# A change to a kernel

A Trainium2 kernel in raw Bass for eight cores. Each change is traced through the code before it is run; then its result is given, and at the end why.

## The inputs

From the reference program:

~~~python
D_MODEL = 2048
BATCH = 4
SEQ = 4096
DEPTH = 2
GRID_W = 64
CTX_LEN = 256
HEAD_DIM = 128
AXIS_DIM = HEAD_DIM // 2
ATT_Q_HEADS = 12
ATT_KV_HEADS = 4
ATT_GROUPS = ATT_Q_HEADS // ATT_KV_HEADS
ATT_WIDTH = ATT_Q_HEADS * HEAD_DIM
KV_WIDTH = ATT_KV_HEADS * HEAD_DIM
AUX_WIDTH = D_MODEL - ATT_WIDTH
AUX_GROUPS = 4
AUX_GROUP_DIM = AUX_WIDTH // AUX_GROUPS
CONV_WIDTH = 3
POOL_WINDOWS = (2, 4, 8, 16)
WINDOW = 128
Q_BLOCK = 128
BAND = Q_BLOCK + 2 * WINDOW
ROPE_THETA = 10000.0
FFN_HIDDEN = -(-8 * D_MODEL // (3 * 256)) * 256
N_MOD = 6
EPS = 1e-6
NEG_INF = -1e30
ATT_SCALE = HEAD_DIM ** -0.5
IN_WIDTHS_AB = (ATT_WIDTH, KV_WIDTH, KV_WIDTH, AUX_WIDTH, AUX_WIDTH, AUX_WIDTH)
IN_WIDTHS_CD = (ATT_WIDTH, KV_WIDTH, KV_WIDTH, AUX_WIDTH)
kernel_name = "hybrid_prefix_dit_block"
def setup_inputs(seed: int = 0) -> dict:
    key = jax.random.key(seed)
    keys = iter(jax.random.split(key, 64))
    f32 = jnp.float32
    def nrm(shape, scale):
        return jax.random.normal(next(keys), shape, f32) * scale
    def gain(n):
        return jnp.ones((n,), f32) + nrm((n,), 0.02)
    d_in_ab = sum(IN_WIDTHS_AB)
    d_in_cd = sum(IN_WIDTHS_CD)
    inp = {}
    inp['x'] = nrm((BATCH, SEQ, D_MODEL), 1.0)
    inp['c'] = nrm((BATCH, D_MODEL), 1.0)
    inp['ctx'] = nrm((BATCH, CTX_LEN, D_MODEL), 1.0)
    inp['c_ctx'] = nrm((D_MODEL,), 1.0)
    inp['l0_norm1_g'] = gain(D_MODEL)
    inp['l0_w_mod'] = nrm((D_MODEL, N_MOD * D_MODEL), 0.5 * D_MODEL ** -0.5)
    inp['l0_b_mod'] = nrm((N_MOD * D_MODEL,), 0.02)
    inp['l0_w_in'] = nrm((D_MODEL, d_in_ab), D_MODEL ** -0.5)
    inp['l0_q_norm_g'] = gain(HEAD_DIM)
    inp['l0_k_norm_g'] = gain(HEAD_DIM)
    inp['l0_conv_w'] = nrm((CONV_WIDTH, AUX_WIDTH), CONV_WIDTH ** -0.5)
    inp['l0_w_out'] = nrm((D_MODEL, D_MODEL), D_MODEL ** -0.5)
    inp['l0_norm2_g'] = gain(D_MODEL)
    inp['l0_w_gate'] = nrm((D_MODEL, FFN_HIDDEN), D_MODEL ** -0.5)
    inp['l0_w_up'] = nrm((D_MODEL, FFN_HIDDEN), D_MODEL ** -0.5)
    inp['l0_w_down'] = nrm((FFN_HIDDEN, D_MODEL), FFN_HIDDEN ** -0.5)
    inp['l1_norm1_g'] = gain(D_MODEL)
    inp['l1_w_mod'] = nrm((D_MODEL, N_MOD * D_MODEL), 0.5 * D_MODEL ** -0.5)
    inp['l1_b_mod'] = nrm((N_MOD * D_MODEL,), 0.02)
    inp['l1_w_in'] = nrm((D_MODEL, d_in_cd), D_MODEL ** -0.5)
    inp['l1_q_norm_g'] = gain(HEAD_DIM)
    inp['l1_k_norm_g'] = gain(HEAD_DIM)
    inp['l1_sink'] = nrm((ATT_Q_HEADS,), 0.5)
    inp['l1_pool_w'] = nrm((AUX_GROUPS, AUX_GROUP_DIM, AUX_GROUP_DIM), AUX_GROUP_DIM ** -0.5)
    inp['l1_pool_scale'] = gain(AUX_WIDTH)
    inp['l1_w_out'] = nrm((D_MODEL, D_MODEL), D_MODEL ** -0.5)
    inp['l1_norm2_g'] = gain(D_MODEL)
    inp['l1_w_gate'] = nrm((D_MODEL, FFN_HIDDEN), D_MODEL ** -0.5)
    inp['l1_w_up'] = nrm((D_MODEL, FFN_HIDDEN), D_MODEL ** -0.5)
    inp['l1_w_down'] = nrm((FFN_HIDDEN, D_MODEL), FFN_HIDDEN ** -0.5)
    inp['final_norm_g'] = gain(D_MODEL)
    return inp
~~~

## The kernel

This version passes the check below. Parts that the changes do not touch are left out, as marked.

~~~python
# ... lines 1 to 3 stand in the diff
import concourse.mybir as mybir
from concourse.bass_utils import run_bass_kernel_spmd
F32 = mybir.dt.float32
BF16 = mybir.dt.bfloat16
AF = mybir.ActivationFunctionType
ALU = mybir.AluOpType
D = 2048
KD = 16
S = 4096
LC = 256
HD = 128
NQH = 12
NKV = 4
FF = 5632
EPS = 1e-6
ATT_SCALE = HD ** -0.5
NOWN = 2176
NT = NOWN + LC
NALL = S + LC
NKT = NALL // 128
XBLK = [(0, 512), (512, 512), (1024, 512), (1536, 512), (2048, 384),
        (2432, 512), (2944, 512), (3456, 512), (3968, 384)]
XPAD = [512, 512, 512, 512, 388, 512, 512, 512, 384]
QBLK = XBLK[:5]
# ... lines 28 to 37 left out
V_CONV = _o + 16
# ... lines 39 to 41 left out
V_SEL = _o + 76
# ... lines 43 to 49 left out
class Slot:
    __slots__ = ("name", "w", "rs", "const", "lo", "hi", "over", "wt", "ws")
    def __init__(self, name):
# ... lines 53 to 56 left out
        self.lo = self.hi = None
        self.over = []
        self.wt = -1
        self.ws = None
class Sched:
    def __init__(self, nc):
        self.nc = nc
        self.q = {e: [] for e in ("pe", "act", "dve", "pool", "sp")}
        self.esem = {e: nc.alloc_semaphore("es_" + e) for e in ("pe", "act", "dve")}
        self.ecnt = {e: 0 for e in self.esem}
        self.waited = {e: {} for e in self.q}
# ... lines 68 to 72 left out
    def _wait(self, eng, tok):
# ... lines 74 to 79 left out
        if self.waited[eng].get(k, 0) >= val:
            return
        self.waited[eng][k] = val
        self.q[eng].append(("wait", sem, val))
    def _deps(self, eng, reads, writes):
        for s in reads:
            for o in s.over:
                assert o.wt <= s.wt, ("stale read", s.name, o.name)
            self._wait(eng, s.w)
            if s.ws:
                for tok in s.ws.values():
                    self._wait(eng, tok)
        for s in writes:
            if s.ws is not None:
# ... lines 94 to 98 left out
    def _mark(self, tok, reads, writes):
# ... lines 100 to 104 left out
        for s in writes:
            if s.ws is not None:
                s.ws[id(sem)] = tok
# ... lines 108 to 111 left out
    def late(self, q, out, in_, key, reads, writes, n=24):
        if not self.plan:
            self.held.append((self.nop + n, (q, out, in_, key, reads, writes)))
# ... lines 115 to 131 left out
    def op(self, eng, fn, reads=(), writes=()):
        if self.plan:
            return
        self.nop += 1
        self._flush(reads, writes)
        self._deps(eng, reads, writes)
        self.ecnt[eng] += 1
        tok = (self.esem[eng], self.ecnt[eng])
        self.q[eng].append(("op", fn, self.esem[eng]))
        self._mark(tok, reads, writes)
    def dma(self, q, out, in_, key, reads=(), writes=()):
# ... lines 143 to 146 left out
    def _dma(self, q, out, in_, key, reads=(), writes=()):
        if key not in self.dsem:
            self.dsem[key] = [self.nc.alloc_semaphore("ds_" + key), 0]
# ... lines 150 to 156 left out
    def finish(self):
        while self.held:
            self._dma(*self.held.popleft()[1])
        for o in self.esem:
            if self.ecnt[o] > 0:
                self._wait("sp", (self.esem[o], self.ecnt[o]))
        for ent in self.dsem.values():
            if ent[1]:
                self._wait("sp", (ent[0], ent[1]))
# ... lines 166 to 192 left out
class Side:
# ... lines 194 to 196 left out
    def add(self, gen):
        self.q.append(gen)
# ... lines 199 to 206 left out
    def drain(self):
        while self.step():
            pass
    def weave(self, main, rate, start=0.0):
        self.credit = -start
        for w in main:
            self.credit += rate * (1.0 if w is None else w)
# ... lines 214 to 219 left out
def build_program():
    nc = bass.Bass("TRN2", target_bir_lowering=False)
    sc = Sched(nc)
# ... lines 223 to 237 left out
    waux = din("w_aux", [4, 6, 128, 1024])
# ... lines 239 to 244 left out
    aux_d = dscr("aux", [4, 128, NT], BF16)
    u_d = dscr("ud", [128, 17, 512], BF16)
    hT_d = dscr("hT", [KD, 128, NT], F32)
    hn_d = dscr("hn", [KD, 128, NT], BF16)
    xn_d = dscr("xn1", [KD, 128, NT], BF16)
    wo_d = dscr("wo1", [4, 128, 8192], BF16)
    ARENA = 53208
    arena = nc.alloc_sbuf_tensor("arena", [128, ARENA], F32)
    slots = []
    class Region:
        def __init__(self, at):
            self.at = at
        def take(self, name, words, parts=1):
            at = self.at
            self.at += words * parts
            assert self.at <= ARENA, (name, self.at)
            ss = []
            for i in range(parts):
                s = Slot(f"{name}{i}")
                s.lo, s.hi = at + i * words, at + (i + 1) * words
                for o in slots:
                    if o.lo < s.hi and s.lo < o.hi:
                        s.over.append(o)
                        o.over.append(s)
                ss.append(s)
            slots.extend(ss)
            return arena[:, at:at + words * parts], ss
    def bf(ap):
        return ap.bitcast(BF16)
    def v3(ap, a):
        return ap.rearrange("p (a b) -> p a b", a=a)
    R = Region(0)
    cb, (s_cb,) = R.take("cb", NCB // 2)
    cb = bf(cb)
    vecs, (s_vecs,) = R.take("vecs", NV)
    dvc, (s_dvc,) = R.take("dvc", 36)
    dvm, s_dvm = R.take("dvm", 32, 12)
    scvp, (s_scvp,) = R.take("scvp", 256)
    scvp = v3(bf(scvp), 16)
    mst, (s_mst,) = R.take("mst", 512)
    one32, (s_one32,) = R.take("one32", 128)
    NRING = 3
    ringa, s_ring = R.take("ring", 4096, NRING)
    ring = [bf(ringa[:, 4096 * i:4096 * (i + 1)]) for i in range(NRING)]
    s_quad = [[[[Slot(f"quad{i}{w}{a}{b}") for b in range(2)] for a in range(2)] for w in range(2)]
              for i in range(NRING)]
    BASE = R.at
    R = Region(BASE)
    xnA, s_xnA = [], []
    for b in range(5):
        a, (s_,) = R.take(f"xnA{b}", 16 * XPAD[b] // 2)
        xnA.append(v3(bf(a), 16))
        s_xnA.append(s_)
    p1 = R.at
    XG, s_XG = R.take("XG", 1024, 9)
    XG = [XG[:, 1024 * i:1024 * (i + 1)] for i in range(9)]
    p2 = R.at
    R2 = Region(p1)
    csA, s_csA = R2.take("csA", NT, 2)
    p3 = R2.at
    zb, (s_zall,) = R2.take("zb", 2440)
    gcS, s_gcS = R2.take("gcS", 512, 2)
# ... lines 307 to 312 stand in the diff
            a, s = R.take(pre + nm, w, k)
            o[nm] = [a[:, w * i:w * (i + 1)] for i in range(k)]
            if h:
                o[nm] = [bf(x) for x in o[nm]]
            o["s_" + nm] = s
        return o
    RA = Region(p2)
    TA = tset(RA, (("ko", 2, 256, 1), ("vb", 2, 256, 1), ("rs", 1, 512, 0), ("ta", 2, 512, 0), ("sqn", 5, 256, 1),
                   ("cs1", 4, 512, 0), ("tr", 1, 512, 0), ("tk", 2, 512, 0), ("t5", 1, 512, 0), ("sqh", 2, 256, 1),
                   ("kn", 2, 256, 1)))
    TX = tset(Region(p2 + 1024), (("tr", 1, 512, 0), ("tk", 1, 512, 0), ("ko", 2, 256, 1), ("kn", 1, 256, 1)), "x")
    TQ = {k: TA[k] + TX.get(k, []) for k in TA}
    TK = dict(TA, tk=TA["tk"] + [mst], s_tk=TA["s_tk"] + [s_mst])
    SQ = [list(TA["sqn"]), list(TA["s_sqn"])]
    at_ta = p2 + 256 * 4 + 512
    for i in range(4):
        a, s = Region(at_ta + 256 * i).take(f"sqx{i}", 256)
        SQ[0].append(bf(a))
        SQ[1] += s
    assert s[0].hi == at_ta + 1024 and TA["s_ta"][0].lo == at_ta and TA["s_ta"][1].hi == at_ta + 1024
    def place(off, name, words, parts=1, half=False):
        a, s = Region(BASE + off).take(name, words, parts)
        o = [a[:, words * i:words * (i + 1)] for i in range(parts)]
        return ([bf(x) for x in o] if half else o), s
    assert p1 - BASE == 19488 and p3 - BASE == 24352 and p2 - BASE == 28704
# ... lines 338 to 341 left out
    for i, off in ((0, 29216), (1, 4352)):
        a, s_qa[i] = Region(BASE + off).take(f"qa{i}_", 256, 16)
        qa[i] = v3(bf(a), 16)
    hnst, s_hnst = place(8448, "hnst", 1024, 2, True)
    hnst = [v3(x, 4) for x in hnst]
    a, s_Xb = Region(BASE + 10496).take("Xb", 512, 16)
    Xb = v3(a, 16)
    TBs = tset(Region(BASE + 24352), (("tA", 2, 512, 0), ("rs", 1, 512, 0), ("ta", 2, 512, 0), ("sq", 2, 512, 0),
# ... lines 350 to 355 left out
    a, s_Pw = Region(BASE + 33312).take("Pw", 256, 10)
    Pw = [bf(a[:, 1280 * i:1280 * (i + 1)]) for i in range(2)]
# ... lines 358 to 371 left out
    class FSet:
        def __init__(self, pre, T, hn, X, aT, S, tmp, hb, sqf):
            self.T, H = T, T // 2
            self.H = H
            def many(nm, w, offs, half=False):
                o, ss = [], []
                for i, off in enumerate(offs):
                    (x,), (y,) = place(off, f"{pre}{nm}{i}_", w, 1, half)
# ... lines 380 to 444 left out
    banks = [pairs[i // 2][:, (i % 2) * 512:(i % 2 + 1) * 512] for i in range(8)]
    s_bank = [Slot(f"bank{i}") for i in range(8)]
    s_dram = {}
    def sd(name):
        if name not in s_dram:
            s_dram[name] = Slot("d_" + name)
            s_dram[name].ws = {}
        return s_dram[name]
    class WStream:
# ... lines 454 to 473 left out
        def take(self, src, reads=()):
            if sc.plan:
                self.items.append((src, reads))
                return 0
            u = self.used
            self.used += 1
            self.pump()
            assert u < self.loaded, "ring too short for what is held"
            return self.slot.pop(u)
        def release(self, i):
            if sc.plan:
                return
            self.free.append(i)
            self.pump()
    ws = WStream()
    def w16(u, n=512):
        return ring[u][:, 0:16 * n].rearrange("p (k n) -> p k n", k=16)
    ones = cb[:, C_ONES:C_ONES + 128]
    rotm = cb[:, C_ROT:C_ROT + 128]
    def vcol(c, n=1):
        return vecs[:, c:c + n]
# ... lines 495 to 502 left out
    def mm(e, out, lhsT, rhs, start, stop):
        return e.matmul(out, lhsT=lhsT, rhs=rhs, start=start, stop=stop)
    def mod_gen(l, p, bk=7):
        for t in range(4):
            u = ws.take(W[l]["mod"][4 * p + t])
            wt = w16(u)
            wb = banks[bk]
            def f1(e, wt=wt, wb=wb):
                for kk in range(4):
                    for g in range(4):
                        k = 4 * kk + g
                        ins = mm(e, wb[32 * g:32 * g + 32, :], scvp[:, k, :], wt[:, k, :], kk == 0, kk == 3)
# ... lines 515 to 520 left out
            def f2(e, wb=wb):
                for cc in range(4):
                    ins = mm(e, wb[:, 2 * cc:2 * cc + 2], mst[:, 128 * cc:128 * cc + 128], vcol(V_SEL, 2), True, True)
# ... lines 524 to 569 left out
        for (lo, hi, j) in segs:
# ... lines 571 to 573 left out
    def apply2(l, pb_, c, segs, ta, s_ta, dst, s_dst, eng="act"):
        for (lo, hi, j) in segs:
# ... lines 576 to 619 left out
    def head_item(u, cc, T, src, s_src, c0, n, gcol, cs, s_cs, store, first=False, last=False, wsrc=None, post=None):
# ... lines 621 to 627 left out
        ko, s_ko = ix(T, "ko", h)
        t5, s_t5 = ix(T, "t5", h)
        def proj():
            pbk.append(next_bank())
            pb = pbk[0]
            if first:
                u[0] = ws.take(wsrc)
            wt = w16(u[0])
            def f(e):
                for k in range(KD):
                    ins = mm(e, banks[pb][:, 0:n], wt[:, k, cc * 128:cc * 128 + 128], src[:, k, c0:c0 + n],
                             k == 0, k == KD - 1)
                return ins
# ... lines 641 to 643 left out
        def s1():
            pb = pbk[0]
# ... lines 646 to 656 left out
        def s2b():
            pb = pbk[0]
# ... lines 659 to 679 left out
    def tok_item(u, T, src, s_src, c0, store, first=False, last=False, wsrc=None, post=None):
        v = vcount[0]
        vcount[0] += 1
        bk = []
        vb, s_vb = ix(T, "vb", v)
        def proj():
# ... lines 686 to 688 left out
            wt = w16(u[0])
            def f(e):
                for k in range(KD):
                    ins = mm(e, banks[bk[0]][:, :], src[:, k, c0:c0 + 128], wt[:, k, :], k == 0, k == KD - 1)
                return ins
# ... lines 694 to 721 left out
    def norm0_gen(i):
# ... lines 723 to 733 left out
        if i == 0:
            for c in range(KD):
                src, ss = xc(c)
                apply1(0, 1, c, segs0(b), src, ss, TA["rs"][0], TA["s_rs"][0], src, ss)
            for t in range(4):
                yield
                for c in range(4 * t, 4 * t + 4):
                    apply2(0, 0, c, segs0(b), *xc(c), xnA[tgt][:, c, :], s_xnA[tgt])
# ... lines 742 to 745 left out
        for c in range(KD + 1):
            if c < KD:
                src, ss = xc(c)
                apply1(0, 1, c, segs0(b), src, ss, TA["rs"][0], TA["s_rs"][0], *ix(TA, "ta", c))
            if c > 0:
                apply2(0, 0, c - 1, segs0(b), *ix(TA, "ta", c - 1), xnA[tgt][:, c - 1, :], s_xnA[tgt])
# ... lines 752 to 756 left out
    def load_csA():
        for t in range(2):
            sc.dma("sp", csA[:, NT * t:NT * (t + 1)], rope[t, :, 0:NT], key=f"csA{t}", writes=[s_csA[t]])
    def stage_a0(side):
# ... lines 761 to 776 left out
        for i, b in enumerate(order0):
            a, n = XBLK[b]
            tgt = i if b > 4 else b
            def pre(i=i):
                side.drain()
# ... lines 782 to 788 left out
            for h in range(NKV):
                it = head_item(uk, h, TK, xnA[tgt], [s_xnA[tgt]], 0, n, DC_QG + 1,
                               (cs[0][:, 0:n], cs[1][:, 0:n]), s_cs,
                               (kT_d[0][h, :, a:a + n], sd(f"kT0_{h}_{b}")),
# ... lines 793 to 798 left out
            for t in range(nt):
                vi.append(tok_item(uv, TA, xnA[tgt], [s_xnA[tgt]], t * 128, vstore(0, a // 128 + t),
# ... lines 801 to 803 left out
        side.drain()
        items = []
        for t in range(3):
            u = [0]
            for hh in range(4):
                for b in range(5):
                    a, n = QBLK[b]
                    h = 4 * t + hh
                    items.append(head_item(u, hh, TQ, xnA[b], [s_xnA[b]], 0, n, DC_QG,
                                           (csA[:, a:a + n], csA[:, NT + a:NT + a + n]), s_csA,
                                           (q_d[0][h, :, a:a + n], sd(f"q0_{b}")),
                                           first=(hh == 0 and b == 0), last=(hh == 3 and b == 4),
                                           wsrc=W[0]["win"][t]))
        nq = len(items)
        conv_items(items)
        for t in range(4):
            def keep(t=t):
                u = ws.take(W[1]["wout"][t])
                sc.dma("sp", wo_d[t], ring[u], key="wo1", reads=[s_ring[u]], writes=[sd(f"wo{t}")])
                ws.release(u)
            items[(12, 32, 52, nq + 7)[t]]["pre"] = keep
        items[nq + 6]["pre"] = lambda: stage_b0(side, 0)
# ... lines 826 to 838 stand in the diff
                    u[0] = ws.take(waux[c])
                    if c == 0:
                        sc.op("dve", lambda e: e.memset(zb[:, :], 0.0), writes=[s_zall])
                wt = w16(u[0], 384)
                o = (1, 2, 0)[which - 1] * 128 if which else 0
                def g(e):
                    for k in range(KD):
                        ins = mm(e, banks[bk[0]][:, 0:n], wt[:, k, o:o + 128], xnA[b][:, k, 0:n], k == 0, k == KD - 1)
                    return ins
                sc.op("pe", g, reads=[s_ring[u[0]], s_xnA[b]], writes=[s_bank[bk[0]]])
                if last:
# ... lines 850 to 856 stand in the diff
                gi = b % 2
                def A1():
                    sc.op("act", lambda e: e.activation(out=gcS[gi][:, 0:n], in_=banks[bk[0]][:, 0:n], func=AF.Copy),
                          reads=[s_bank[bk[0]]], writes=[s_gcS[gi]])
                items.append(dict(proj=f, s1=A1))
                f2, bk2, n2 = aproj(c, 2, b, False, False)
                def A2():
                    for (lo, hi, zc) in zcols(b):
                        sc.op("dve", lambda e, lo=lo, hi=hi, zc=zc: e.tensor_tensor(
                            out=zb[:, zc:zc + hi - lo], in0=banks[bk2[0]][:, lo:hi], in1=gcS[gi][:, lo:hi], op=ALU.mult),
# ... lines 867 to 899 stand in the diff
        i = 0
        while i < len(flat):
            g = [flat[i]]
            if gs == 2 and i + 1 < len(flat) and units[flat[i + 1][0]]["N"] == units[flat[i][0]]["N"]:
                g.append(flat[i + 1])
            groups.append(g)
            i += len(g)
        NG = len(groups)
        LA = len(S) // gs - 1
        LP = 1 if gs == 2 else 2
        first_g, last_g = {}, {}
        for gi, g in enumerate(groups):
            for ui, ti in g:
                first_g.setdefault(ui, gi)
                last_g[ui] = gi
# ... lines 915 to 922 left out
        cnt = [0, 0, 0]
        def nxt(k, bufs, sl):
            b = cnt[k] % len(bufs)
            cnt[k] += 1
# ... lines 927 to 968 left out
        def qk(gi):
            for k, (ui, ti) in enumerate(groups[gi]):
                un = units[ui]
                n = un["N"]
                out = banks[sb(gi, k)][:, 0:n]
                if un.get("a"):
                    out = out.rearrange("p (a b) -> p a b", a=un["a"])
                sc.op("pe", lambda e, un=un, ti=ti, out=out: mm(e, out, un["tiles"][ti][0], un["q"], True, True),
                      reads=un["kvs"] + un["qs"], writes=[s_bank[sb(gi, k)]])
# ... lines 978 to 994 left out
        def pv(gi):
            for k, (ui, ti) in enumerate(groups[gi]):
                un = units[ui]
                n = un["N"]
                ob = O[ui % 2]
                sc.op("pe", lambda e, un=un, ti=ti, k=k, n=n, ob=ob: mm(
                    e, banks[ob][:, 0:n], un["tiles"][ti][1], P(gi, k, n), ti == 0, ti == len(un["tiles"]) - 1),
                    reads=un["kvs"] + [s_P[gi % 4]], writes=[s_bank[ob]])
# ... lines 1003 to 1011 left out
        def fin(ui):
            un = units[ui]
# ... lines 1014 to 1037 left out
        for ui, un in enumerate(units):
# ... lines 1039 to 1064 left out
    def band_gen(units, S, O, DB):
        NU, LA = len(units), len(S) - 1
        def qk(si):
            un = units[si // 5]
            bk = S[si % len(S)]
            def f(e):
                for (k, lo, hi) in un["qk"][si % 5]:
                    ins = mm(e, banks[bk][:, lo:hi], k, un["q"][:, lo:hi], True, True)
                return ins
# ... lines 1074 to 1102 left out
        def pv(h, j):
            un = units[h]
# ... lines 1105 to 1107 left out
            def f(e):
                for (v, lo, hi) in un["pv"][k]:
                    ins = e.matmul(banks[ob][:, lo:hi], lhsT=v, rhs=p[:, lo:hi], start=j == 0, stop=j == 4,
                                   skip_group_check=True)
                return ins
# ... lines 1113 to 1121 left out
        def out(h):
            un = units[h]
# ... lines 1124 to 1128 left out
        for h, un in enumerate(units):
# ... lines 1130 to 1158 left out
    def load_qa(l, p, part=None):
        b = ORD[l][p]
        a, n = QBLK[b]
        i = (p + l) % 2
        qrd = [sd(f"q0_{b}")] if l == 0 else [sd(f"q1x_{t}_{si}") for t in range(2) for si, (x, y) in enumerate(SPL0[t])
                                              if a < TB[t][0] + y and TB[t][0] + x < a + n]
        for t in range(3 if part != 1 else 0):
            sc.dma("sp", qa[i][:, 4 * t:4 * t + 4, 0:n], q_d[l][4 * t:4 * t + 4, :, a:a + n].rearrange("h p n -> p h n"),
                   key=f"qa{i}{t}", reads=qrd, writes=s_qa[i][4 * t:4 * t + 4])
        if l == 0 and part != 0:
            sc.dma("sp", qa[i][:, 12:16, 0:n], aux_d[:, :, a:a + n].rearrange("h p n -> p h n"),
                   key=f"qa{i}3", reads=[sd(f"aux_{b}")], writes=s_qa[i][12:16])
# ... lines 1171 to 1173 left out
    def load_Xb(l, p, only=None):
        b = ORD[l][p]
        a, n = QBLK[b]
        for g in range(4) if only is None else (only,):
            if l == 0:
                src = xB[b][g].rearrange("p (c n) -> p c n", c=4)[:, :, 0:n]
                rd = []
            else:
                src = hT_d[4 * g:4 * g + 4, :, a:a + n].rearrange("c p n -> p c n")
                rd = hslots(a, n, "L0")
            sc.dma("sp", Xb[:, 4 * g:4 * g + 4, 0:n], src, key=f"Xb{g}", reads=rd, writes=s_Xb[4 * g:4 * g + 4])
# ... lines 1185 to 1191 left out
    def norm2_gen(l, p, nblk, cost=0.7, eng="act"):
        b = ORD[l][p]
        for c in range(KD + 1):
            if c < KD:
                apply1(l, 4, c, oseg(b), Xb[:, c, :], s_Xb[c], TBs["rs"][0], TBs["s_rs"][0], *ix(TBs, "ta", c))
            if c > 0:
                d = c - 1
                h = (d // 4) % 2
                apply2(l, 3, d, oseg(b), *ix(TBs, "ta", d), hnst[h][:, d % 4, :], s_hnst[h], eng)
                if d % 4 == 3:
                    hn_store(l, b, d)
            if p + 1 < nblk and c > 0 and c % 4 == 0:
                load_Xb(l, p + 1, c // 4 - 1)
            yield cost
    def wout_gen(l, p, nblk, F, prev, ahead=0, last=False, mid=None):
        b = ORD[l][p]
        a, n = QBLK[b]
# ... lines 1209 to 1214 left out
        def square(d):
# ... lines 1216 to 1219 left out
            else:
                sc.op("dve", lambda e: e.tensor_tensor(out=sq[:, 0:n], in0=Xb[:, d, 0:n], in1=Xb[:, d, 0:n],
                                                       op=ALU.mult), reads=[s_Xb[d]], writes=[s_sq])
        def add(d):
            if d > 0:
                sq, s_sq = ix(TBs, "sq", d)
                sc.op("dve", lambda e: e.tensor_tensor(out=acc[:, 0:n], in0=acc[:, 0:n], in1=sq[:, 0:n], op=ALU.add),
                      reads=[s_acc, s_sq], writes=[s_acc])
        for t in range(4):
            u = ws.take(W[0]["wout"][t]) if l == 0 else ws.take(wo_d[t], [sd(f"wo{t}")])
            wt = w16(u)
            for c in range(4):
                dch = 4 * t + c
                bk = F[dch % len(F)]
                if last and t == 0 and c == 0:
                    for c_ in range(4):
                        def f0(e, wt=wt, c=c_, bk=F[c_]):
                            for k in list(range(8)) + list(range(12, 16)):
                                ins = mm(e, banks[bk][:, 0:n], wt[:, k, c * 128:c * 128 + 128], qa[i][:, k, 0:n],
                                         k == 0, False)
                            return ins
                        sc.op("pe", f0, reads=[s_ring[u]] + s_qa[i][0:8] + s_qa[i][12:16], writes=[s_bank[F[c_]]])
# ... lines 1242 to 1245 left out
                for kq in range(4) if not (last and t == 0) else ():
                    def f(e, wt=wt, c=c, kq=kq, bk=bk):
                        for k in range(4 * kq, 4 * kq + 4):
                            ins = mm(e, banks[bk][:, 0:n], wt[:, k, c * 128:c * 128 + 128], qa[i][:, k, 0:n],
                                     k == 0, k == KD - 1)
                        return ins
                    sc.op("pe", f, reads=[s_ring[u]] + s_qa[i][4 * kq:4 * kq + 4], writes=[s_bank[bk]])
                    if kq == 0:
# ... lines 1254 to 1256 left out
                    if kq == 3 and dch > 0:
                        square(dch - 1)
                    if kq == 2 and dch > 1:
                        add(dch - 2)
                    if kq < 3:
                        yield 1.0
                if last and t == 0:
                    def f1(e, wt=wt, c=c, bk=bk):
                        for k in range(8, 12):
                            ins = mm(e, banks[bk][:, 0:n], wt[:, k, c * 128:c * 128 + 128], qa[i][:, k, 0:n],
                                     False, k == 11)
                        return ins
                    sc.op("pe", f1, reads=[s_ring[u]] + s_qa[i][8:12], writes=[s_bank[bk]])
# ... lines 1270 to 1273 left out
                if c == 3:
                    ws.release(u)
                for (lo, hi, j) in oseg(b):
                    sc.op("dve", lambda e, dch=dch, lo=lo, hi=hi, j=j, bk=bk: e.scalar_tensor_tensor(
                        out=Xb[:, dch, lo:hi], in0=banks[bk][:, lo:hi], scalar=mcol(l, j, 2, dch),
                        in1=Xb[:, dch, lo:hi], op0=ALU.mult, op1=ALU.add),
                        reads=[s_bank[bk], s_mod(l, 2), s_Xb[dch]], writes=[s_Xb[dch]])
                if c == 3:
                    sc.late("sp", hT_d[4 * t:4 * t + 4, :, a:a + n].rearrange("c p n -> p c n"),
                            Xb[:, 4 * t:4 * t + 4, 0:n], f"hs{t}", s_Xb[4 * t:4 * t + 4], [sd(f"hm{l}_{b}")], 60)
                yield 1.0 if len(F) > 1 else 1.3
        if p + 2 < nblk:
            load_qa(l, p + 2)
        square(KD - 1)
        yield 1.0 if l == 0 else 3.0
        add(KD - 2)
        add(KD - 1)
        yield 1.0 if l == 0 else 3.0
        bk = F[0]
        sc.op("pe", lambda e: mm(e, banks[bk][:, 0:n], one32[:, :], acc[:, 0:n], True, True),
              reads=[s_acc, s_one32], writes=[s_bank[bk]])
        rstd(n, bk, TBs["rs"][0][:, 0:n], TBs["s_rs"][0])
        yield 1.5
    def wout_last(side, l, p, nblk, prev):
# ... lines 1298 to 1304 stand in the diff
        side.add(norm2_gen(l, p, nblk, 2.0))
    def stage_b0(side, step=1):
        kvl = [(p, g) for p in range(5) for g in range(NKV)]
        def kv_load(k):
            if k >= len(kvl):
                return
            b, g = kvl[k]
            i = k % 2
            sc.dma("sp", kvb[i][:, 0:NALL], kT_d[0][g], key=f"kv{i}k",
                   reads=[sd(f"kT0_{g}_{x}") for x in range(9)], writes=[s_kvb[i]])
            sc.dma("sp", kvb[i][:, NALL:2 * NALL], v_d[0][g].rearrange("p t d -> p (t d)"), key=f"kv{i}v",
                   reads=[sd(f"v0_{t}") for t in range(NKT)] + [s_kvb[i]], writes=[s_kvb[i]])
        if step == 0:
            kv_load(0)
# ... lines 1319 to 1326 stand in the diff
            q, s_q = qa[p % 2], s_qa[p % 2]
            new = []
            for g in range(NKV):
                k = NKV * p + g
                kv = kvb[k % 2]
# ... lines 1332 to 1341 stand in the diff
                                        out=q[:, h, 0:n], outs=[s_q[h]], hook=hook if h == 3 * g else None))
                else:
                    sl = s_q[3 * g:3 * g + 3]
                    new.append(dict(q=q[:, 3 * g:3 * g + 3, 0:128], qs=sl, N=384, a=3, tiles=tiles, kvs=kvs,
                                    out=q[:, 3 * g:3 * g + 3, 0:128], outs=sl, hook=hook))
                    for h in range(3 * g, 3 * g + 3):
# ... lines 1348 to 1366 stand in the diff
                sc.dma("sp", dst[:, :, 0:256], kT_d[1][:, :, NOWN:NT].rearrange("g p n -> p g n"), key="kc1",
                       reads=[sd("kT1_1")], writes=[s_])
            else:
                sc.dma("sp", dst[:, :, :].rearrange("p g (t d) -> p g t d", t=2),
                       v_d[1][:, :, 17:19, :].rearrange("g p t d -> p g t d"), key="vc1",
                       reads=[sd("v1_17"), sd("v1_18")], writes=[s_])
        load_ub(0)
        kw_load(0)
        load_qa(1, 0)
    def win(b):
        j0 = 4 * b
        return j0, max(j0 - 1, 0), min(j0 + 4, 16)
    def load_ub(b):
        if b < 4:
            j0, lo, hi = win(b)
            sc.dma("sp", ub[:, 0:hi - lo + 1, :], u_d[:, lo:hi + 1, :], key="ub",
                   reads=[sd(f"u_{t}") for t in range(lo, hi + 1)], writes=[s_ub])
    def kw_load(b):
        if b < 4:
# ... lines 1386 to 1388 left out
            sc.dma("sp", kw[i][:, :, 0:128 * nb], kT_d[1][:, :, 128 * lo:128 * (hi + 1)].rearrange("g p n -> p g n"),
                   key=f"kw{i}", reads=[sd("kT1_0")] + ([sd("kT1_1")] if b > 1 else []), writes=[s_kw[i]])
            sc.dma("sp", vw[i][:, :, 0:128 * nb].rearrange("p g (t d) -> p g t d", d=128),
                   v_d[1][:, :, lo:hi + 1, :].rearrange("g p t d -> p g t d"), key=f"vw{i}",
                   reads=[sd(f"v1_{t}") for t in range(lo, hi + 1)], writes=[s_vw[i]])
    def stage_b1(side):
        def pool_gen(b, F=(6, 7)):
            j0, lo, hi = win(b)
            i = (b + 1) % 2
            for g in range(4):
                b0, b1 = F[g % 2], F[(g + 1) % 2]
                def f(e, g=g, b0=b0):
                    for qt in range(4):
                        jt = j0 + qt
                        rels = [r for r in (-1, 0, 1) if lo <= jt + r <= hi]
                        for ii, r in enumerate(rels):
                            wh = 3 if (jt == 0 and r == 0) else (r + 1)
                            bm = cb[:, C_BM + (g * 4 + wh) * 128:C_BM + (g * 4 + wh + 1) * 128]
                            ins = mm(e, banks[b0][:, qt * 128:(qt + 1) * 128],
                                     ub[:, jt + r - lo, g * 128:(g + 1) * 128], bm, ii == 0, ii == len(rels) - 1)
                    return ins
                sc.op("pe", f, reads=[s_ub, s_cb], writes=[s_bank[b0]])
                pi = g % 2
                sc.op("act", lambda e, pi=pi, b0=b0: e.activation(out=pls[pi][:, :], in_=banks[b0][:, :], func=AF.Copy),
                      reads=[s_bank[b0]], writes=[s_pls[pi]])
                yield
                sc.op("pe", lambda e, g=g, pi=pi, b1=b1: mm(e, banks[b1][:, :], cb[:, C_PW + g * 128:C_PW + (g + 1) * 128],
                                                     pls[pi][:, :], True, True),
                      reads=[s_pls[pi], s_cb], writes=[s_bank[b1]])
                sc.op("dve", lambda e, g=g, b1=b1: e.tensor_scalar(out=qa[i][:, 12 + g, :], in0=banks[b1][:, :],
                                                            scalar1=vcol(V_PSC + g), scalar2=None, op0=ALU.mult),
                      reads=[s_bank[b1], s_vecs], writes=[s_qa[i][12 + g]])
                yield 1.5
            load_ub(b + 1)
        load_Xb(1, 0)
        load_qa(1, 1)
        steps = [iter(())]
# ... lines 1426 to 1432 left out
        for b in range(4):
# ... lines 1434 to 1436 left out
            for h in range(NQH):
# ... lines 1438 to 1449 left out
                def begin(b=b):
                    side.drain()
                    if b > 1:
                        steps[0] = norm2_gen(1, b - 2, 4)
                    side.add(beside(pool_gen(b), steps[0], 7))
                def start(b=b):
                    kw_load(b + 1)
                    if b > 0:
                        side.add(wout_gen(1, b - 1, 4, (6, 7), steps[0]))
                units.append(dict(q=q[:, h, :], s_q=s_qa[1 - i][h], lo=0 if j0 else 128, qk=parts(kt, kc1),
                                  pv=parts(vt, vc1), kvs=[s_kc1, s_vc1, s_kw[i], s_vw[i]], sink=dcol(DC_SINKE + h),
                                  rate=(0.2, 1.4, 1.55, 1.55)[b], hooks=[(-3, begin), (6, start)] if h == 0 else []))
        side.weave(band_gen(units, (0, 1, 2), (3, 4), 5), 1.0)
        side.drain()
        wout_last(side, 1, 3, 4, norm2_gen(1, 2, 4))
# ... lines 1465 to 1496 left out
    def ffn_gen(l, tb, loads, after=None):
# ... lines 1498 to 1500 left out
        H, N = fs.H, fs.N
        hn, s_hn, X, s_X, S, s_S, tmp, s_tmp = fs.hn, fs.s_hn, fs.X, fs.s_X, fs.S, fs.s_S, fs.tmp, fs.s_tmp
# ... lines 1503 to 1535 left out
        def unit(u, wh, ui, f0, sums):
# ... lines 1537 to 1556 left out
            pb = [banks[i][:, 0:N] for i in (a, b, c)]
# ... lines 1558 to 1560 left out
            def prod(A, sA, B, sB, out, s_out, start):
                def f(e):
                    for k in range(8):
                        ins = e.matmul(out, lhsT=A[:, k, :], rhs=B[k], start=start and k == 0, stop=k == 7,
                                       skip_group_check=True)
                    return ins
                sc.op("pe", f, reads=[sA] + sB, writes=[s_out])
# ... lines 1568 to 1623 left out
                        def f():
                            if len(us_) < jj + 2:
                                us_.append(ws.take(W[l]["wgu"][half * 11 + jj + 1]))
                            ssum(us_[jj + 1], 0, m)
# ... lines 1628 to 1658 left out
        for half in range(2):
# ... lines 1660 to 1671 left out
            def add():
                if pend:
                    o, so, a, b = pend.pop(0)
                    sc.op("dve", lambda e: e.tensor_tensor(out=accf[:, a:b], in0=accf[:, a:b], in1=o, op=ALU.add),
                          reads=[s_accf, so], writes=[s_accf])
            for t in range(8):
                u = ws.take(W[l]["wd"][half * 8 + t])
                wt = ring[u][:, 0:5632].rearrange("p (f n) -> p f n", f=22)
                for c2 in range(2):
# ... lines 1681 to 1683 left out
                    for si, (a, b) in enumerate(spl):
                        bk = q[0] % 4
                        q[0] += 1
                        def f(e, a=a, b=b, bk=bk, c2=c2, wt=wt):
                            for f_ in range(22):
                                ins = mm(e, banks[bk][:, 0:b - a], wt[:, f_, c2 * 128:c2 * 128 + 128], aT[f_][:, a:b],
                                         f_ == 0, f_ == 21)
                            return ins
# ... lines 1692 to 1739 left out
        for si, (a, b) in enumerate(spl):
# ... lines 1741 to 1747 left out
            for t in range(8):
                u = ws.take(W[l]["wd"][8 + t])
                wt = ring[u][:, 0:5632].rearrange("p (f n) -> p f n", f=22)
                for c2 in range(2):
# ... lines 1752 to 1756 left out
                    def f(e, a=a, b=b, bk=bk, c2=c2, wt=wt):
                        for f_ in range(22):
                            ins = mm(e, banks[bk][:, 0:b - a], wt[:, f_, c2 * 128:c2 * 128 + 128], aT[f_][:, a:b],
                                     f_ == 0, f_ == 21)
                        return ins
# ... lines 1762 to 1797 left out
    def norm1_gen(tb):
# ... lines 1799 to 1802 left out
        for g in range(KD // w):
            for si, (a, b) in enumerate(SPL0[tb]):
                n = b - a
                segs = [(0, n, 0)]
                if tb == 1 and b > NOWN - c0:
                    m = max(NOWN - c0 - a, 0)
                    segs = ([(0, m, 0)] if m else []) + [(m, n, 1)]
# ... lines 1810 to 1812 left out
        cnt = [0]
        def compute(p, X, s_X):
            g, a, b, segs = p[3:]
# ... lines 1816 to 1849 left out
    def load_xn1(g):
        T = TB[0][1]
        sc.dma("sp", xn1[0][g], xn_d[2 * g:2 * g + 2, :, 0:T].rearrange("c p n -> p c n"),
               key=f"xn1{g}", reads=[sd(f"xn1_{g}")], writes=[s_xn1[0][g]])
    def a1_items(side, tb):
# ... lines 1855 to 1876 left out
        for which in range(2):
# ... lines 1878 to 1897 left out
        items[0]["pre"] = pre if tb == 0 else (lambda: (side.drain(), pre()))
# ... lines 1899 to 1901 left out
    def body():
        hcount[0] = vcount[0] = bcount[0] = 0
        side = Side()
# ... lines 1905 to 1910 left out
        side.drain()
# ... lines 1912 to 1915 left out
        side.drain()
# ... lines 1917 to 1920 left out
        side.drain()
        side.add(paced(final_gen(), 6.0))
        side.weave(ffn_gen(1, 1, {}), 1.0)
        side.drain()
    sc.plan = True
    body()
    sc.plan = False
# ... lines 1928 to 1998 left out
def _tiles(w, kp, n):
    w = np.asarray(w, np.float32)
    K, N = w.shape
# ... lines 2002 to 2021 left out
def kernel(**inp):
# ... lines 2023 to 2032 left out
    for core in range(8):
# ... lines 2034 to 2061 left out
        cw = np.asarray(inp["l0_conv_w"], f32)
        if mirror:
            cw = cw[::-1]
# ... lines 2065 to 2069 left out
        cv = np.zeros((128, 16, 2), f32)
# ... lines 2071 to 2084 left out
    for core in range(8):
# ... lines 2086 to 2092 left out
~~~

## The check

Each version is built for the chip and then run in the instruction-level simulator with its race detector on. The run must end, and the outputs must be finite and agree with the reference within bounds. A version can fail by a data race, a semaphore race, a deadlock, NaN or inf, wrong values, a read of memory that it has not written, or a refusal by the build. The simulator fills memory that was never written with NaN and refuses most reads of bytes that still belong to an earlier tile.

## Change 1, to the kernel above

~~~diff
--- before.py
+++ after.py
@@ -1,3 +1,4 @@
+import itertools
 import numpy as np
 from collections import deque
 import concourse.bass as bass
@@ -307,6 +308,12 @@
     gcS = [gcS[:, 512 * i:512 * i + 512] for i in range(2)]
     cvt, (s_cvt,) = R2.take("cvt", 512)
     assert R2.at <= p2
+    sv, (s_sv,) = Region(BASE + 28336).take("sv", 20)
+    (zb2, (s_zb2,)), (cvt2, (s_cvt2,)) = (Region(BASE + o).take(nm, w) for o, nm, w in
+                                          ((25376, "zb2", 1420), (27820, "cvt2", 512)))
+    gcB, s_gcB = Region(BASE + 26796).take("gcB", 512, 2)
+    koB, s_koB = Region(BASE + 28448).take("koB", 256, 2)
+    koB = [bf(koB[:, 256 * i:256 * (i + 1)]) for i in range(2)]
     def tset(R, spec, pre=""):
         o = {}
         for nm, k, w, h in spec:
@@ -826,13 +833,12 @@
         for _ in pipe(items):
             pass
     def conv_items(items):
-        zseg = {4: [(0, 128, 2049), (128, 384, 2179), (384, 385, 2177)]}
         cnt = [0, 0]
         u = [0]
         def aproj(c, which, b, first, last):
             bk = []
             cnt[0] += 1
-            n = QBLK[b][1] + (1 if b == 4 and which else 0)
+            n = 512
             def f():
                 bk.append(next_bank())
                 if first:
@@ -850,7 +856,7 @@
                     ws.release(u[0])
             return f, bk, n
         def zcols(b):
-            return zseg.get(b, [(0, 512, 1 + 512 * b)])
+            return [(0, 512, 1 + 512 * b)]
         for c in range(4):
             def gcu(b, c=c):
                 f, bk, n = aproj(c, 1, b, b == 0, False)
@@ -867,33 +873,95 @@
                             reads=[s_bank[bk2[0]], s_gcS[gi]], writes=[s_zall])
                 items.append(dict(proj=f2, s1=A2))
             def gb(b, c=c):
-                f, bk, n = aproj(c, 0, b, False, b == 4)
+                f, bk, n = aproj(c, 0, b, False, b == 1)
                 p = cnt[1]
                 cnt[1] += 1
                 a = QBLK[b][0]
                 def A():
-                    cw = V_CONV + 3 * c
-                    for (lo, hi, zc) in zcols(b)[:2]:
-                        m = hi - lo
-                        o = cvt[:, lo:hi]
-                        sc.op("dve", lambda e, o=o, zc=zc, m=m: e.tensor_scalar(
-                            out=o, in0=zb[:, zc:zc + m], scalar1=vcol(cw + 1), scalar2=None, op0=ALU.mult),
-                            reads=[s_zall, s_vecs], writes=[s_cvt])
-                        for d, w in ((-1, 0), (1, 2)):
-                            sc.op("dve", lambda e, o=o, zc=zc, m=m, d=d, w=w: e.scalar_tensor_tensor(
-                                out=o, in0=zb[:, zc + d:zc + d + m], scalar=vcol(cw + w), in1=o,
-                                op0=ALU.mult, op1=ALU.add), reads=[s_zall, s_vecs, s_cvt], writes=[s_cvt])
+                    m = 512 - 2 * b
+                    taps(zb, s_zall, 1 + 512 * b, m, c, cvt, s_cvt)
                     ko, sko = ix(TA, "ko", p)
-                    sc.op("dve", lambda e: e.tensor_tensor(out=ko[:, 0:n], in0=banks[bk[0]][:, 0:n], in1=cvt[:, 0:n],
+                    sc.op("dve", lambda e: e.tensor_tensor(out=ko[:, 0:m], in0=banks[bk[0]][:, 0:m], in1=cvt[:, 0:m],
                                                            op=ALU.mult),
                           reads=[s_bank[bk[0]], s_cvt], writes=[sko])
-                    sc.late("sp", aux_d[c, :, a:a + n], ko[:, 0:n], f"{sko.name}", [sko], [sd(f"aux_{b}")])
+                    if b == 1:
+                        sc.op("act", lambda e: e.activation(out=sv[:, 5 * c:5 * c + 2], in_=banks[bk[0]][:, 510:512],
+                                                            func=AF.Copy), reads=[s_bank[bk[0]]], writes=[s_sv, s_bank[bk[0]]])
+                        sc.op("act", lambda e: e.activation(out=sv[:, 5 * c + 2:5 * c + 5], in_=zb[:, 1022:1025],
+                                                            func=AF.Copy), reads=[s_zall], writes=[s_sv])
+                    sc.late("sp", aux_d[c, :, a:a + m], ko[:, 0:m], f"{sko.name}", [sko], [sd(f"aux_{b}")])
                 items.append(dict(proj=f, s1=A))
             gcu(0)
-            for b in range(1, 5):
-                gcu(b)
-                gb(b - 1)
-            gb(4)
+            gcu(1)
+            gb(0)
+            gb(1)
+    def taps(z, s_z, zc, m, c, cv, s_cv, lo=0):
+        cw = V_CONV + 3 * c
+        o = cv[:, lo:lo + m]
+        sc.op("dve", lambda e: e.tensor_scalar(out=o, in0=z[:, zc:zc + m], scalar1=vcol(cw + 1), scalar2=None,
+                                               op0=ALU.mult), reads=[s_z, s_vecs], writes=[s_cv])
+        for d, w in ((-1, 0), (1, 2)):
+            sc.op("dve", lambda e, d=d, w=w: e.scalar_tensor_tensor(
+                out=o, in0=z[:, zc + d:zc + d + m], scalar=vcol(cw + w), in1=o, op0=ALU.mult, op1=ALU.add),
+                reads=[s_z, s_vecs, s_cv], writes=[s_cv])
+    def conv_gen(bk):
+        segs = {2: [(0, 512, 3)], 3: [(0, 512, 515)], 4: [(0, 128, 1027), (128, 384, 1157), (384, 385, 1155)]}
+        cnt = [0]
+        sc.op("dve", lambda e: e.memset(zb2[:, :], 0.0), writes=[s_zb2])
+        pb = banks[bk]
+        for c in range(4):
+            u = ws.take(waux[c])
+            wt = w16(u, 384)
+            def prod(which, b, n):
+                for kq in range(4):
+                    def f(e, kq=kq):
+                        for k in range(4 * kq, 4 * kq + 4):
+                            ins = mm(e, pb[:, 0:n], wt[:, k, 128 * which:128 * which + 128], xnA[b][:, k, 0:n],
+                                     k == 0, k == KD - 1)
+                        return ins
+                    sc.op("pe", f, reads=[s_ring[u], s_xnA[b]], writes=[s_bank[bk]])
+                    if kq < 3:
+                        yield 1.0
+            def conv(b):
+                n, a = QBLK[b][1], QBLK[b][0]
+                for lo, hi, zc in segs[b][:2]:
+                    taps(zb2, s_zb2, zc, hi - lo, c, cvt2, s_cvt2, lo)
+                ko, sko = koB[cnt[0] % 2], s_koB[cnt[0] % 2]
+                cnt[0] += 1
+                sc.op("dve", lambda e: e.tensor_tensor(out=ko[:, 0:n], in0=pb[:, 0:n], in1=cvt2[:, 0:n], op=ALU.mult),
+                      reads=[s_bank[bk], s_cvt2], writes=[sko])
+                sc.late("sp", aux_d[c, :, a:a + n], ko[:, 0:n], f"{sko.name}", [sko], [sd(f"aux_{b}")])
+            sc.op("act", lambda e, c=c: e.activation(out=zb2[:, 0:3], in_=sv[:, 5 * c + 2:5 * c + 5], func=AF.Copy),
+                  reads=[s_sv], writes=[s_zb2])
+            for b in (2, 3, 4):
+                n = QBLK[b][1] + (b == 4)
+                yield from prod(1, b, n)
+                g, s_g = gcB[:, 512 * (b % 2):512 * (b % 2) + n], s_gcB[b % 2]
+                sc.op("act", lambda e, g=g, n=n: e.activation(out=g, in_=pb[:, 0:n], func=AF.Copy),
+                      reads=[s_bank[bk]], writes=[s_g])
+                yield 1.3
+                yield from prod(2, b, n)
+                for lo, hi, zc in segs[b]:
+                    sc.op("dve", lambda e, lo=lo, hi=hi, zc=zc, g=g: e.tensor_tensor(
+                        out=zb2[:, zc:zc + hi - lo], in0=pb[:, lo:hi], in1=g[:, lo:hi], op=ALU.mult),
+                        reads=[s_bank[bk], s_g], writes=[s_zb2])
+                yield 1.3
+                if b == 2:
+                    taps(zb2, s_zb2, 1, 2, c, cvt2, s_cvt2)
+                    ko, sko = koB[cnt[0] % 2], s_koB[cnt[0] % 2]
+                    cnt[0] += 1
+                    sc.op("dve", lambda e, ko=ko, c=c: e.tensor_tensor(
+                        out=ko[:, 0:2], in0=sv[:, 5 * c:5 * c + 2], in1=cvt2[:, 0:2], op=ALU.mult),
+                        reads=[s_sv, s_cvt2], writes=[sko])
+                    sc.late("sp", aux_d[c, :, 1022:1024], ko[:, 0:2], f"{sko.name}", [sko], [sd("aux_1")])
+                else:
+                    yield from prod(0, b - 1, 512)
+                    conv(b - 1)
+                    yield 1.3
+            yield from prod(0, 4, 384)
+            ws.release(u)
+            conv(4)
+            yield 1.3
     def attn_gen(units, gs, S, O, DB):
         flat = [(ui, ti) for ui, un in enumerate(units) for ti in range(len(un["tiles"]))]
         groups = []
@@ -1298,7 +1366,7 @@
         xs = xsum_gen(l, 0)
         for k, _ in enumerate(wout_gen(l, p, nblk, (0, 1, 2, 3), prev, 0, True,
                                        lambda: load_hn(l, 0, (0, 4, 1, 5, 2, 6, 3, 7)))):
-            if k >= 28:
+            if k >= 24:
                 next(xs, None)
         for _ in xs:
             pass
@@ -1319,8 +1387,8 @@
             load_qa(0, 0, 0)
             return
         load_qa(0, 0, 1)
-        load_qa(0, 1)
-        steps = [iter(())]
+        load_qa(0, 1, 0)
+        steps, tail = [iter(())], [None]
         units = []
         for p, b in enumerate(ORD[0]):
             n = QBLK[b][1]
@@ -1332,10 +1400,7 @@
                 tiles = [(kv[:, 128 * t:128 * t + 128], kv[:, NALL + 128 * t:NALL + 128 * t + 128], None)
                          for t in range(NKT)]
                 kvs = [s_kvb[k % 2]]
-                def hook(k=k):
-                    kv_load(k + 1)
-                    if k == 1:
-                        load_Xb(0, 0)
+                hook = lambda k=k: kv_load(k + 1)
                 if b < 4:
                     for h in range(3 * g, 3 * g + 3):
                         new.append(dict(q=q[:, h, 0:n], qs=[s_q[h]], N=n, tiles=tiles, kvs=kvs,
@@ -1348,19 +1413,23 @@
                         new.append(dict(q=q[:, h, 128:384], qs=[s_q[h]], N=256, tiles=tiles[17:19],
                                         kvs=kvs, out=q[:, h, 128:384], outs=[s_q[h]]))
             for un in new:
-                un["rate"] = (0.105, 0.345, 0.4, 0.97, 0.4)[p]
+                un["rate"] = (0.78, 0.345, 0.4, 0.97, 0.4)[p]
             def start(p=p):
                 steps[0] = norm2_gen(0, p - 2, 5, 0.7, "dve") if p > 1 else iter(())
                 side.add(wout_gen(0, p - 1, 5, (7,), steps[0], 5))
+                if p == 4:
+                    tail[0] = norm2_gen(0, 3, 5, 0.7, "dve")
+                    side.add(itertools.islice(tail[0], 9))
             if p > 0:
-                new[0]["before"] = side.drain
+                new[0]["before"] = side.drain if p > 1 else lambda: (side.drain(), load_Xb(0, 0), load_qa(0, 1, 1))
                 new[0]["start"] = start
             units += new
+        side.add(conv_gen(7))
         for p in (2, 3, 4):
             side.add(mod_gen(0, p))
         side.weave(attn_gen(units, 2, (0, 1, 2, 3), (4, 5), 6), 1.0, 1.0)
         side.drain()
-        wout_last(side, 0, 4, 5, norm2_gen(0, 3, 5))
+        wout_last(side, 0, 4, 5, tail[0])
     def b1_loads():
         for t, (dst, s_) in enumerate(((kc1, s_kc1), (vc1, s_vc1))):
             if t == 0:
~~~

### Trace

1. The hunks, in order.
   - Line 1: imports `itertools`.
   - Arena: new names `sv` (20 words), `zb2` (1420), `cvt2` (512), `gcB` (2×512) and `koB` (2×256), placed at BASE offsets.
   - `conv_items`: covers blocks 0 and 1 only; `n = 512`; `gb` uses `taps`, stores `m = 512 - 2*b` columns and saves five columns per `c` in `sv`.
   - `taps` and `conv_gen(bk)`: the convolution for blocks 2 to 4 as a side generator on bank 7, with ring slots from `ws.take(waux[c])`.
   - `wout_last`: the threshold moves from 28 to 24.
   - `stage_b0`: `load_qa(0, 1, 0)`, a simpler hook, a new rate for p=0, `tail`, new `before` functions, `side.add(conv_gen(7))`, and `wout_last` taking `tail[0]`.

2. Arena space. R2 gives csA 19488..24352, zb 24352..26792, gcS 26792..27816 and cvt 27816..28328. The new ranges are zb2 25376..26796, gcB 26796..27820, cvt2 27820..28332, sv 28336..28356 and koB 28448..28960. They are disjoint from each other, and sv lies past cvt. `koB`'s second half lies on TA's first `ko` slot at 28704. `take` records every overlap in `over`, and `_deps` asserts against a stale read; lines 94 to 98, which hold the rest of the write waits, are left out. No total grows past `ARENA`, because these ranges lie inside existing ones.

3. Does the zb2 indexing match the old zb? Token t was at 1+t and is now at t−1021: token 1024 maps to 3, and segment 4 starts at 1027 against the old 2049, a shift of 1022. The context part is at 1157..1412, its right tap reaches 1413, and the width is 1420. Column 384 goes to 1155, which is the right neighbour of 1154. Columns 1156 and 1413 stay zero from the memset. The head columns 0..2 come from `sv[:, 5c+2:5c+5]`, which is `zb[:, 1022:1025]`, or tokens 1021 to 1023. All agree.

4. Does the two-column seam come out right? `gb(1)` stores 510 columns, and ACT saves bank columns 510 and 511. In `conv_gen`, after block 2, `taps(zb2, s_zb2, 1, 2, ...)` gives tokens 1022 and 1023 from 1021..1024, all present. They go to `aux_d[c, :, 1022:1024]`. This closes.

5. Could the ACT read of the bank collide with the DVE multiply of the same bank? The Trainium skill's PSUM page says that even two reads by different engines in one bank and quadrant collide. The ACT op names `s_bank[bk[0]]` in `writes`, a declaration that makes it wait on the recorded readers, DVE's multiply included. The deciding lines 94 to 104 are left out, but the printed declaration is the right kind.

6. The closures of `conv_gen` come next. `Sched.op` does not run `fn`; it stores it: `self.q[eng].append(("op", fn, self.esem[eng]))`. The functions are called when the queues are emitted, after `body()` has ended. Every name that a stored function takes from an enclosing scope therefore has its final value. Existing functions inside loops bind such names, as in `def f1(e, wt=wt, wb=wb)` and `def f(e, wt=wt, c=c, kq=kq, bk=bk)`.

7. Each stored function in `conv_gen`'s loop over `c` is checked for this.
   - ACT head copy: `c=c` is bound.
   - ACT gate copy: `g=g, n=n` are bound.
   - DVE product: `lo, hi, zc, g` are bound.
   - Seam multiply: `ko=ko, c=c` are bound.
   - `conv`: `ko` and `n` are locals of each call.
   - `taps`: its values are locals of each call.
   - `prod`: `which`, `b` and `n` are parameters of each call, and `kq=kq` is bound.
   - `wt` in `prod`'s `f`: it belongs to `conv_gen` itself, assigned once per `c` by `wt = w16(u, 384)`, and it is not bound.

8. What does `f` then read? `conv_gen` is run to its end by the drain before p=1, so the cell of `wt` holds the value from c=3. Every PE instruction of c=0, 1, 2 and 3 is emitted with the c=3 ring slot as weights. The declared dependency `reads=[s_ring[u], s_xnA[b]]` is evaluated at the call, so its waits and marks name the slot of the current `c`.

9. The slots. `NRING = 3`. `conv_gen` stands first in the side queue, with `mod_gen` added behind it, and it holds one slot at a time, released after the last projection of each `c`. Pump's exact order is left out (454 to 473). With three free slots taken in turn, c=0,1,2 use X,Y,Z, and c=3 uses X once c=0 has released it.
   - c=0: the emitted read is X, by luck the right one.
   - c=1: the declared slot is Y and the emitted read is X. `release` for c=0 has already pumped, so the DMA of `waux[3]` into X waits only for c=0's PE reads. PE waits only for Y's load, which is older.
   - c=2: the declared slot is Z and the emitted read is X, again with no wait on X's load.
   - c=3: X, declared and loaded.

10. Is the c=1 read ordered with that DMA by anything else? The DMA is issued on a queue after a wait on PE's count at the end of c=0. PE's next projections wait on bank 7 being read out by ACT and DVE and on the load of Y. None of these waits is on X's new load. The Trainium skill's DMA page says that only the full completion semaphore shows that data has landed, and PE first waits for that count at c=3. The DMA write of X and the PE reads of X in c=1 are thus unordered. In another slot rotation the c=3 slot still differs from at least one earlier `c`'s slot, since three slots serve prefetched loads, and that mismatch reads bytes whose load PE has not waited for.

11. A step 9 qualification: if the timing let the load land first, c=1 and c=2 would multiply by channel 3's weights and give finite wrong values at the end. The race detector meets the unordered accesses before outputs are compared.

12. Remaining places, briefly.
   - `load_qa(0, 1, 0)` skips the aux quarter, and `load_qa(0, 1, 1)` follows the drain, after conv_gen's stores were handed to `late`.
   - `load_Xb` moves to the same place.
   - `islice(tail[0], 9)` advances the same generator that `wout_last` finishes, so nothing runs twice.
   - TBs ranges overlapping zb2 and gcB are used by `wout_gen` only after that drain.

13. Weighing. Layout, indices and the seam hold. The one firm fault is the unbound `wt`: PE in c=1 and c=2 reads a ring slot that its waits do not name while the `waux[3]` load writes it. The forecast is a data race in SBUF, with wrong values behind it.

Verdict before the run: it fails with a data race (chance of passing: 4 in 100).

### Result

The version failed with a data race.

~~~text
RaceCondition: Single-core race (core 0)
READ(arena) without proper synchronization with prior op WRITE(arena) that updates ds_ring0 to 160, but this READ only waited on ds_ring0 >= 144. The prior op is SDMA packets on SWDGE queue 0 (qPoolDynamic) engines 0,1,2,3,4,5,6,7,8,9,10,11,12,13,14,15 (#25 on engine 0).
Prior Instruction I-65623 :  PL DMACopy out=[dt.bfloat16@arena_set+6508:[[106416, 128], [1024, 6], [1, 1024]]] in=[dt.float32@w_aux_set+2359296:[[1024, 128], [131072, 6], [1, 1024]]] queue=qPoolDynamic mode=Copy oob_is_err=True cce_op=AluOpType.bypass single_packet=False ant_dge_precooked=False  update:S[ds_ring0]+=16
Current Instruction I-3857 :  PE Matmult out=[dt.float32@pair3_set+512:[[1024, 128], [1, 512]]] in=[dt.bfloat16@arena_set+47468:[[106416, 128], [1, 512]], dt.bfloat16@arena_set+6636:[[106416, 128], [1, 128]]] start_tensor_calc=True stop_tensor_calc=False tile_size=(128, 128) tile_position=(0, 0) 
~~~

## Trying a fix

Steps 8 to 10 found this. `w_aux_set+2359296` is `waux[3]`, raising `ds_ring0` to 160. The PE read at `arena_set+6636` is ring 0 with `which=1`; its moving operand is `xnA[2]`. It waited only for 144. Binding `wt` matches each read to its declared slot.

~~~diff
--- before.py
+++ after.py
@@ -915,5 +915,5 @@
             def prod(which, b, n):
                 for kq in range(4):
-                    def f(e, kq=kq):
+                    def f(e, kq=kq, wt=wt):
                         for k in range(4 * kq, 4 * kq + 4):
                             ins = mm(e, pb[:, 0:n], wt[:, k, 128 * which:128 * which + 128], xnA[b][:, k, 0:n],
~~~

Each stored `f` now keeps the ring view of its own `c`, so the weights read are those of `s_ring[u]`, whose load PE awaits and whose reuse waits for PE. No count or space total changes. A hidden fault could remain in the overlaid `koB`, `zb2` or `qa` ranges or in the split generator `tail[0]`; their printed ranges and ordering look sound, so passing is likely. Chance of passing: 88 in 100.

The patched version passed the check.

The run confirms the cause: with `wt=wt` in `prod`'s `f` the check passes; the patched version was not run on a chip. The patch cures the fault, since each projection now reads the slot that its `reads` name. It adds no wait and gives up no part of the change. The printed code shows no other place with this slip. The pass covers the change as a whole, so no single hunk of it is proven alone.

## Why change 1 failed

The rule is Python's, seen in `Sched.op`: it only stores the function, so an unbound name is read when the function is called later. Before the change the convolution was safe because `aproj` assigned `wt` inside its own `f`, a fresh local at each call; other loops bound it as a default. A chip would be harmed: by the Trainium skill's DMA page data has landed only at the full count, and other channels' weights are the wrong operand.

The trace in hindsight. The forecast was right. Step 8 decided it, with step 6's deferred call and step 7's list of bound names. Steps 9 and 10 rested on left-out `WStream` lines for the slot rotation; the message settles that `waux[3]` went into slot 0 and that PE lacked a wait for it, but does not print the value of `c` for the reader. The emission loop behind step 6 is also left out; the result bears it out. Step 11's wrong values belong to the same fault, and no run reached them. The patched version's pass shows no failure in the layout, the seam and the bank accesses of steps 2 to 5 in the simulator.

To carry over. When a change adds functions that are stored and called later, list every name each takes from an enclosing generator or loop, and check that any name reassigned there, such as a ring slot's view, is bound as a default or is a fresh local of a call that is never reassigned afterwards, so that it agrees with the dependency declared beside it.
